# A change to a kernel

A Trainium2 kernel in raw Bass. Each change is traced through the code before it is run; then its result is given, and at the end why.

## The inputs

From the reference program:

~~~python
D_MODEL = 2048
BATCH = 1
SEQ = 256
DEPTH = 1
DEC_BATCH = 8
DEC_SEQ = 4
PAST_LEN = 1024
PAGE_SIZE = 128
HEAD_DIM = 64
MIX_A = D_MODEL // 2
H_A = MIX_A // HEAD_DIM
DIL_GROUPS = ((128, 1), (512, 4), (2048, 16))
WIN_MAX = 2048
N_BUCKETS = 32
MAX_DISTANCE = 2048
MIX_B = D_MODEL - MIX_A
H_B = 4
DV_B = MIX_B // H_B
DK_B = DV_B // 2
KEY_B = H_B * DK_B
GATE_RANK = 16
GATE_TAU = 16.0
GLA_CHUNK = 16
D_FF = ((8 * D_MODEL // 3 + 255) // 256) * 256
CONV_W = 3
EPS = 1e-6
ATTN_SCALE = HEAD_DIM ** -0.5
SPLIT_SIZES = (MIX_A, MIX_A, MIX_A, KEY_B, KEY_B, MIX_B, MIX_B, GATE_RANK)
IN_COLS = sum(SPLIT_SIZES)
kernel_name = 'hybrid_dilated_gla_convffn_step'
_drawn_inputs = setup_inputs
def setup_inputs(seed: int = 0) -> dict:
    key = jax.random.key(seed)
    ks = jax.random.split(key, 25)
    nrm = lambda i, shape, scale: scale * jax.random.normal(ks[i], shape, jnp.float32)
    gain = lambda i, shape: 1.0 + nrm(i, shape, 0.05)
    wbuf = min(WIN_MAX, PAST_LEN)
    return {
        'x_prompt': nrm(0, (BATCH, SEQ, D_MODEL), 1.0),
        'x_sample': nrm(1, (DEC_BATCH, DEC_SEQ, D_MODEL), 1.0),
        'cache_k_win': nrm(2, (DEPTH, DEC_BATCH, wbuf, H_A, HEAD_DIM), 1.0),
        'cache_v_win': nrm(3, (DEPTH, DEC_BATCH, wbuf, H_A, HEAD_DIM), 1.0),
        'state_gla': nrm(4, (DEPTH, DEC_BATCH, H_B, DK_B, DV_B), 1.0),
        'state_conv': nrm(5, (DEPTH, DEC_BATCH, CONV_W - 1, D_FF), 1.0),
        'c_prompt': nrm(6, (BATCH, D_MODEL), 1.0),
        'c_sample': nrm(7, (DEC_BATCH, D_MODEL), 1.0),
        'rel_bias': nrm(8, (N_BUCKETS, H_A), 0.5),
        'norm1_g': gain(9, (DEPTH, D_MODEL)),
        'norm2_g': gain(10, (DEPTH, D_MODEL)),
        'w_ada': nrm(11, (DEPTH, D_MODEL, 6 * D_MODEL), 0.5 * D_MODEL ** -0.5),
        'b_ada': nrm(12, (DEPTH, 6 * D_MODEL), 0.02),
        'w_in': nrm(13, (DEPTH, D_MODEL, IN_COLS), D_MODEL ** -0.5),
        'q_norm_g': gain(14, (DEPTH, HEAD_DIM)),
        'k_norm_g': gain(15, (DEPTH, HEAD_DIM)),
        'w_gate2': nrm(16, (DEPTH, GATE_RANK, KEY_B), GATE_RANK ** -0.5),
        'b_gate2': nrm(17, (DEPTH, KEY_B), 0.1),
        'a_out_g': gain(18, (DEPTH, HEAD_DIM)),
        'gla_out_g': gain(19, (DEPTH, DV_B)),
        'w_out': nrm(20, (DEPTH, D_MODEL, D_MODEL), D_MODEL ** -0.5),
        'w_up': nrm(21, (DEPTH, D_MODEL, 2 * D_FF), D_MODEL ** -0.5),
        'conv_w': nrm(22, (DEPTH, CONV_W, D_FF), CONV_W ** -0.5),
        'conv_b': nrm(23, (DEPTH, D_FF), 0.02),
        'w_down': nrm(24, (DEPTH, D_FF, D_MODEL), D_FF ** -0.5),
    }
def setup_inputs(seed=0):
    import zlib
    import numpy as np
    out = dict(_drawn_inputs(seed))
    spreads = {}
    factors = {'q_norm_g': 5.875, 'a_out_g': 5.344, 'gla_out_g': 8.0, 'conv_b': 27.297}
    for name, (base, spread) in spreads.items():
        noise = np.random.default_rng([zlib.crc32(name.encode()), seed]).standard_normal(out[name].shape)
        drawn = base * np.exp(spread * noise) if base else spread * noise
        out[name] = __import__('jax').numpy.asarray(drawn.astype(out[name].dtype))
    for name, factor in factors.items():
        out[name] = (out[name] * factor).astype(out[name].dtype)
    return out
~~~

## The kernel

This version passes the check below. Parts that the changes do not touch are left out, as marked.

~~~python
import math
from contextlib import ExitStack
import concourse.bass as bass
import numpy as np
from concourse import mybir
F32 = mybir.dt.float32
F32R = mybir.dt.float32r
ACT = mybir.ActivationFunctionType
ALU = mybir.AluOpType
AX_X = mybir.AxisListType.X
P = 128
D = 2048
SEQ = 256
NB, TS = 8, 4
NS = NB * TS
TOK = SEQ + NS
# ... lines 17 to 31 left out
LN_EXP = "natural_log_exp_and_others"
# ... lines 33 to 98 left out
    def step(self, name):
        assert self.names[self.at] == name, (self.names[self.at], name)
        self.at = (self.at + 1) % len(self.names)
        return self.sem, 1
    def upto(self, name, turn=0):
        return self.sem, (turn + 1) * len(self.names) + self.names.index(name) + 1
def build(nc, a, o, bias_rows):
    ctx = ExitStack()
    with ctx:
# ... lines 108 to 121 left out
        proj = sb("proj", [P, 48, TOK])
# ... lines 123 to 145 left out
        ps = ctx.enter_context(nc.psum_tensor("ps", [P, 8, 512], F32))
# ... lines 147 to 152 left out
        projf = proj[:, :, :].rearrange("p n c -> p (n c)")
# ... lines 154 to 242 left out
        used = sem("chunks_used")
        tile_a, tile_v = sem("first_tiles_kept"), sem("second_tiles_kept")
# ... lines 245 to 305 left out
        RG = st("gla_gated", "o")
        RA = st("gla_scalar", "abs", "exp", "ln", "eq", "eqs", "eks", "ekd", "ekds", "dec", "vrows",
                *(f"ki{i}" for i in range(8)), "att_rows", "stp", "os_rows", "sq", "lnr", "rs")
        RS = st("gla_gates", "r0", "r1")
# ... lines 310 to 323 left out
        CH_IN, CH_OUT, CH_UP, CH_DOWN = 0, 96, 128, 304
# ... lines 325 to 350 left out
        UNITS = list(range(24, 40, 2))
        UNITS += [16, 18, 0, 8, 2, 10, 4, 12, 20, 6, 14, 22]
        UNITS += [40, 42, 44, 46]
        ORDER = [0, 1, 4, 5, 2, 3, 6, 7]
        CHUNKS = [(n, 0) for n in (*ORDER, 8, 9)] + [(n, c) for c in range(1, 4) for n in ORDER]
        CHUNKS += [(n, c) for c in range(1, 4) for n in (8, 9)]
        R0, FIRST, SPLIT, TURNED = 20, 10, len(CHUNKS), 32
        CHUNKS += [(n, c) for n in range(10, 24) for c in range(4)]
        def kept(n):
            return CHUNKS.index((n, 3)) + 1 if n < 10 else SPLIT + n - 9
        def kept_tile(tile):
            return kept(UNITS.index(tile))
        def head_at(h):
            return 28 + 8 * h
        def pair_at(p):
            return 63 + 4 * p
# ... lines 367 to 370 left out
        def bank_of(n, t):
            return (2 * n + t) % 3
        LAST = pair_at(PAIRS - 1) + 6
# ... lines 374 to 376 left out
        def in_chunk_of(store, j):
            if j < SPLIT:
# ... lines 379 to 431 left out
        def _(sp):
# ... lines 433 to 445 left out
            def in_load(w):
# ... lines 447 to 451 left out
                if w < SPLIT // 2:
                    e, c = CHUNKS[2 * w]
                    sp.dma_start(slab(slot, 4, 512), w_in[:, 4 * c:4 * c + 4, P * UNITS[e]:P * UNITS[e] + 512]
                                 ).then_inc(full[slot], 16)
                else:
                    half_load(w_in, w % 2, P * UNITS[w // 2], slot)
            def out_half(w):
                n, c = out_chunk(2 * w)
                if w >= 2:
                    sp.wait_ge(lo_done, CH_OUT + 2 * w - 2)
# ... lines 462 to 497 left out
                    for b in range(2):
                        far = a[cache][0][2 * g + b, 0:PAST // 2].rearrange("(a r) h d -> a r (h d)", r=16)[:, 0:TS]
                        sp.dma_start(dst[:, b, :], far).then_inc(landed, 16)
                else:
                    s_ = PAST // 2 + P * (t - 1)
                    near = a[cache][0][2 * g:2 * g + 2, s_:s_ + P].rearrange("b p h d -> p b (h d)")
                    sp.dma_start(dst, near).then_inc(landed, 16)
            def keys(g, t):
                cache_tile("cache_k_win", g, t, key_slab(t), keys_in[t])
            def values(g, t):
                cache_tile("cache_v_win", g, t, value_slab(t), vals_in[t])
            def first_keys(t):
                sp.wait_ge(s0_out, 128)
                sp.wait_ge(raw_used, RAW_OUT - 1 + t)
                keys(0, t)
            asks = [(2 * w - 5.3, in_load, w) for w in range(2, 48)]
            asks += [(ADA_AT[a_ - 4] + 1.2, lead_load, a_) for a_ in range(4, 24)]
            asks += [(LATE_AT[r - 2] + 1.4 if r >= 2 else ADA_AT[20 + r] + 1.2, late_load, r) for r in range(32)]
            asks += [(LATE_AT[30 + t] + 1.4, first_keys, t) for t in range(2)]
            for _, ask, which in sorted(asks, key=lambda ask: ask[0]):
                ask(which)
            sp.wait_ge(lo_done, CH_OUT - 2)
            keys(0, 2)
            sp.wait_ge(lo_done, CH_OUT)
            keys(0, 3)
            keys(0, 4)
            sp.wait_ge(used, CH_OUT + BUFS - 2)
# ... lines 525 to 531 stand in the diff
            for g in range(NB // 2):
                more = g < NB // 2 - 1
                if more:
                    sp.wait_ge(*ST[1].upto("k3", g))
                    keys(g + 1, 0)
                    keys(g + 1, 1)
                    sp.wait_ge(*ST[1].upto("k7", g))
                    keys(g + 1, 2)
                    keys(g + 1, 3)
                else:
                    sp.wait_ge(*ST[1].upto("k7", g))
                    out_half(0)
                if g:
                    sp.wait_ge(*SO.upto("v0", g - 1))
                    for t in range(3):
                        values(g, t)
                    sp.wait_ge(*SO.upto("v", g - 1))
                    for t in range(3, KT):
                        values(g, t)
                if more:
                    sp.wait_ge(*ST[1].upto("k9", g))
                    keys(g + 1, 4)
            sp.wait_ge(*ST[1].upto("k9", 3))
            out_half(1)
            out_half(2)
            last_load(0)
            last_load(1)
# ... lines 559 to 698 left out
        def _(pe):
# ... lines 700 to 741 left out
            def idle_products(bank, n):
                for _ in range(n):
                    mm(ps[:, bank, 0:256], ident, con[:, 0:256], start=True, stop=True)
# ... lines 745 to 757 left out
                              start=(k == 0), stop=(k == KD - 1))
                last.then_inc(raw_used, 1)
            def ada_turn(bank):
                pe.sem_inc(row_turns, 1)
                for n in range(4):
                    last = mm(ps[:, bank, NC9 * n:NC9 * n + NC9], mrow[:, P * n:P * n + P], sum_groups, start=True, stop=True)
                return last
            def early_slab(s):
                i, half = s // 8, s // 4 % 2
                if i and s % 4 == 0:
                    pe.wait_ge(*AA.upto("rows_b" if half else "rows_a", i - 1))
                place, slot, landed = ada_home(s)
                pe.wait_ge((full, first_in, lead_in)[place][slot], landed)
                ada_slab(7 if half else 3, s, slab(slot, 4, 512) if place == 0 else (first_rows, lead_rows)[place - 1][slot])
            def early_turn(i, half):
                pe.wait_ge(*AA.upto("rows_b" if half else "rows_a", i))
                if half == 0:
                    pe.wait_ge(*AV.upto("mod", i - 1))
                ada_turn(6 if half else 5).then_inc(*AT.step("turn_b" if half else "turn_a"))
            idle_products(6, 6)
            for k in range(8):
                x_turns(k)
                if k == 5:
                    condition_turns()
            vectors()
            for k in range(8, KD):
                x_turns(k)
# ... lines 785 to 790 stand in the diff
            for s in range(5, 7):
                early_slab(s)
            idle_products(3, 3)
            early_slab(7)
            idle_products(3, 1)
            early_turn(0, 1)
            idle_products(7, 8)
            def three(out, w_hi, w_lo, x_hi, x_lo, start, stop):
                mm(out, w_hi, x_hi, start=start, stop=False)
                mm(out, w_hi, x_lo, start=False, stop=False)
                return mm(out, w_lo, x_hi, start=False, stop=stop)
            def late_ada(r):
                G = r // KD
                slot, landed = late_slab(r)
                if r == 0:
                    pe.wait_ge(*AA.upto("rows_a", 3))
                if r % KD == 0:
                    pe.wait_ge(*BS.upto(*late("rows", G - 1)))
                    pe.wait_ge(*BV.upto(*late("mod", G - 1)))
                pe.wait_ge(full[slot], landed)
                tile_slab(3, r % KD, ring[:, slot, 0:D])
            def last_slab(z):
                spare, at, landed = last_home(z)
                pe.wait_ge(gate_in[at] if spare else full[at], landed)
                tile_slab(5 + z // KD, z % KD, gate_rows[:, at, :] if spare else ring[:, at, 0:D])
            def late_turn(G):
                pe.wait_ge(*BS.upto(*late("rows", G)))
# ... lines 818 to 836 left out
            def in_chunk(j):
# ... lines 838 to 843 left out
                if j < SPLIT:
                    for t in range(2):
                        if j >= TURNED:
                            pe.wait_ge(tile_a if t else tile_v, j - 1 + t)
                        elif j >= 2:
                            pe.wait_ge(tile_v if t else tile_a, j - 1)
# ... lines 850 to 853 left out
                elif c == 0:
                    for t in range(2):
                        pe.wait_ge(tile_a if t else tile_v, kept(n) - 1 - (1 - t))
                        for k in range(4):
                            last = product(bank_of(n, t), k, t, k == 0, False)
                else:
                    for k in range(4):
                        for t in range(2):
                            last = product(bank_of(n, t), k, t, False, c + k == 6)
# ... lines 863 to 886 left out
            def head(h, r):
# ... lines 888 to 892 left out
                if r == 2:
                    pe.wait_ge(*RN.upto("o1", h - 1))
                    n = UNITS.index(32 + 2 * h)
                    pe.wait_ge(tile_a, kept(n))
                    pe.wait_ge(tile_v, kept(n))
                    for t in range(2):
                        for e in range(2):
                            turn(ps[:, 5, 256 * t + P * e:256 * t + P * e + P], proj[:, 32 + 2 * h + e, P * t:P * t + P],
                                 ident)
                    for e in range(2):
                        last = turn(ps[0:NS, 6, P * e:P * e + P], proj[:, 32 + 2 * h + e, SEQ:TOK], ident)
                    last.then_inc(*RT.step("vrows"))
                if r == 4:
# ... lines 906 to 909 left out
                    if h == 0:
                        pe.wait_ge(tile_v, TURNED)
# ... lines 912 to 952 left out
            def pair(p, r):
# ... lines 954 to 959 left out
                if r == 2:
                    pe.wait_ge(*TV.upto("k", p))
                    pe.wait_ge(*TA.upto("probT", p - 1))
                    pe.wait_ge(tile_a, kept_tile(16 + 2 * (p // 2)))
                    pe.wait_ge(tile_v, kept_tile(16 + 2 * (p // 2)))
                    for g, src in enumerate((qkst[:, 1, :], proj[:, 16 + p, :])):
# ... lines 966 to 986 left out
                    for t in range(2):
                        for e in range(2):
                            h = slice(HD * e, HD * e + HD)
                            last = mm(ps[h, 4, P * t:SEQ], vrows[:, t, h], probT[:, e, SEQ * t:SEQ + P * t],
                                      start=(t == 0), stop=(t == 1))
                    last.then_inc(*TT.step("out"))
            pe.wait_ge(*PV_.upto("bias_s"))
            pe.wait_ge(*NM[0].upto("ms"))
            for j in range(LAST):
                if j < CH_OUT:
                    in_chunk(j)
                if j == 25:
                    gate_rank()
                if j - 1 in ADA_AT[3::4]:
                    half = ADA_AT[3::4].index(j - 1)
                    early_turn(1 + half // 2, half % 2)
                if j - 1 in LATE_AT[KD - 1::KD]:
                    late_turn(LATE_AT.index(j - 1) // KD)
                for s in range(24):
                    if ADA_AT[s] == j:
                        early_slab(8 + s)
                for r in range(32):
                    if LATE_AT[r] == j:
                        late_ada(r)
                for h in range(H_B):
                    head(h, j - head_at(h))
                for p in range(PAIRS):
                    pair(p, j - pair_at(p))
            pe.wait_ge(*TO.upto("out", PAIRS - 1))
            def key_turns(g, n):
                for t in {0: (0, 1), 4: (2, 3), 8: (4,)}.get(n, ()):
                    pe.wait_ge(keys_in[t], arrived(t, g))
                for e in range(2):
                    pe.wait_ge(*SK[e].upto(f"k{(n - 2) % 10}", g if n >= 2 else g - 1))
                    for q, (i, t, j) in enumerate(key_unit(n, e)):
                        c = P * head_pair(i, j)
                        last = turn(ps[:, 2 * (n % 2) + e, P * q:P * q + P], key_slab(t)[:, i // 2, c:c + P], ident)
                    last.then_inc(*ST[e].step(f"k{n}"))
            def query(g, i, j):
                return qd[g % 2][:, 32 * (4 * i + j):32 * (4 * i + j) + 32]
            def scores(g, n):
                if n == 0:
                    pe.wait_ge(*SQ.upto("qd", g))
                    pe.wait_ge(*SV.upto("biased", g - 1))
                for e in range(2):
                    pe.wait_ge(*SK[e].upto(f"k{n}", g))
                if n < 8:
                    for i in range(4):
                        last = mm(ps[32 * i:32 * i + 32, 4, 256 * (n // 4):256 * (n // 4) + 256], query(g, i, n % 4),
                                  kcT[:, (2 * g + n) % 4, 256 * i:256 * i + 256], start=(n % 4 == 0), stop=(n % 4 == 3))
                else:
                    for j in (2 * (n - 8), 2 * (n - 8) + 1):
                        for i in range(4):
                            c = 512 * (j % 2) + P * i
                            last = mm(ps[32 * i:32 * i + 32, 5, 0:P], query(g, i, j), kcT[:, (2 * g + n) % 4, c:c + P],
                                      start=(j == 0), stop=(j == 3))
                last.then_inc(*SB.step(f"s{n}"))
            def new_scores(g):
# ... lines 1045 to 1090 left out
            def head_sums(n):
# ... lines 1092 to 1094 left out
                for k in range(4):
                    last = mm(ps[:, 4 + k, 0:TOK], halves, proj[:, 8 + 4 * n + k, :], start=True, stop=True)
                last.then_inc(*OT.step(f"sums{n}"))
            def out_product(m, ks=range(4)):
                n, c = out_chunk(m)
                pe.wait_ge(lo_done, CH_OUT + m + 1)
# ... lines 1101 to 1158 left out
            def up_turn(i, par):
# ... lines 1160 to 1165 left out
                if i == 0:
                    idle_products(2, 2)
# ... lines 1168 to 1229 left out
        def _(act):
# ... lines 1231 to 1233 left out
            for s_ in (PA_, *NA, *NH, AA, BS, GA, TA, SA, SK[0], RA, RS, OG, OA, FA, DA):
                act.sem_inc(s_.sem, len(s_.names))
            act.wait_ge(c_in, 32)
            f(crow, crow, ACT.Silu).then_inc(*PA_.step("silu_c"))
            act.preload_act_table_set(LN_EXP)
# ... lines 1239 to 1258 left out
            def norm_hi(j):
                for k in range(4):
                    t = 4 * j + k
                    act.wait_ge(*NG[0].upto(f"r{k}", j))
                    f(hhi[:, t, :], hraw[:, t, :], ACT.Copy).then_inc(*NH[0].step(f"h{k}"))
            def norm2_hi(j):
                act.wait_ge(*NG[1].upto("s", j))
                f(hhi[:, 4 * j:4 * j + 4, SEQ:TOK], hraw[:, 4 * j:4 * j + 4, SEQ:TOK], ACT.Copy).then_inc(*NH[1].step("hs"))
# ... lines 1267 to 1271 left out
            def hi(i, j, slabs, chunks, turn=16, n=CHUNK, loads=None):
# ... lines 1273 to 1275 left out
                f(whi[:, j % BUFS, 0:n], ring[:, s % SLOTS, n * (j % 2):n * (j % 2) + n],
                  ACT.Copy).then_inc(hi_done, 1)
            def in_hi(j):
# ... lines 1279 to 1281 left out
                rows = slab(slot, 4, 512) if j < SPLIT else slab(slot, 8, 256)
                f(whi[:, j % BUFS, :].rearrange("p (k c) -> p k c", k=4), in_chunk_of(rows, j),
                  ACT.Copy).then_inc(hi_done, 1)
            def late_rows(G):
                act.wait_ge(raw_used, RAW_ADA2 + KD * G + KD)
                act.wait_ge(*BT.upto(*late("turn", G - 1)))
                if G == 0:
                    act.wait_ge(*AT.upto("turn_b", 3))
                f(mrow[:, :], ps[:, (3, 3, 5, 6)[G], :], ACT.Copy).then_inc(*BS.step(f"rows{G % 2}"))
            def spent(i, chunks, j):
                act.wait_ge(used, i * 16 + (chunks + BUFS + j))
            def ada_rows(i, half):
                act.wait_ge(raw_used, 8 * i + 4 * half + 4)
                act.wait_ge(*AT.upto("turn_a" if half else "turn_b", i - 1 + half))
                f(mrow[:, :], ps[:, 7 if half else 3, :], ACT.Copy).then_inc(*AA.step("rows_b" if half else "rows_a"))
            norm_squares()
            root(0, roots)
            ada_rows(0, 0)
            ada_rows(0, 1)
            in_hi(0)
            norm_hi(0)
            for j in range(1, 4):
                in_hi(j)
            def early_copy(j):
                act.wait_ge(used, CH_IN + BUFS + j + 1)
                act.wait_ge(*PV_.upto("bias_s"))
                f(proj[:, UNITS[CHUNKS[j][0]], :], ps[:, early_banks(j)[0], 0:TOK], ACT.Copy).then_inc(tile_a, 1)
            def tile_copy(n):
                act.wait_ge(used, CH_IN + BUFS + 4 * n + 4)
                if n == R0:
# ... lines 1312 to 1325 stand in the diff
                    act.wait_ge(*RT.upto(f"att{c - 4}", h))
                n = 32 * (c + 1)
                f(ki[c % 4][:, 0:n], cum[:, 0:n], ACT.Exp, scale=-1 / TAU,
                  bias=rb[:, c:c + 1]).then_inc(*RA.step(f"ki{c}"))
            def head(h, r):
                if r == 1:
                    act.wait_ge(*RV.upto("z", h))
                    f(ex, zb, ACT.Abs).then_inc(*RA.step("abs"))
                    act.wait_ge(*RA.upto("abs", h))
                    f(ex, ex, ACT.Exp, scale=-1.0).then_inc(*RA.step("exp"))
                    act.wait_ge(*RA.upto("exp", h))
                    f(ex, ex, ACT.Ln, bias=1.0).then_inc(*RA.step("ln"))
                if r == 3:
                    act.wait_ge(*RV.upto("dd", h))
                    f(qp, qp, ACT.Exp, scale=1 / TAU).then_inc(*RA.step("eq"))
                    f(qe, cums, ACT.Exp, scale=1 / TAU).then_inc(*RA.step("eqs"))
                    f(ke, cums, ACT.Exp, scale=-1 / TAU).then_inc(*RA.step("eks"))
                    f(kd[:, 0:SEQ], cum, ACT.Exp, scale=-1 / TAU, bias=rb[:, 8:9]).then_inc(*RA.step("ekd"))
                    f(kd[:, SEQ:TOK], kd[:, SEQ:TOK], ACT.Exp, scale=1 / TAU).then_inc(*RA.step("ekds"))
                    f(dec, cums.rearrange("p (b t) -> p b t", t=TS)[:, :, TS - 1], ACT.Exp,
                      scale=1 / TAU).then_inc(*RA.step("dec"))
                    act.wait_ge(*RT.upto("vrows", h))
                    f(vbr[:, 0:2, :].rearrange("p t c -> p (t c)"), ps[:, 5, :], ACT.Copy)
# ... lines 1349 to 1357 stand in the diff
                if r == 6:
                    act.wait_ge(*RT.upto("state", h))
                    if h:
                        act.wait_ge(stp_out, 16 * h)
                    f(stp, ps[:, 4, 0:DV], ACT.Copy).then_inc(*RA.step("stp"))
                    act.wait_ge(*RT.upto("os_rows", h))
                    f(os_rows, ps[:, 5, :].rearrange("p (n c) -> p n c", n=2), ACT.Copy).then_inc(*RA.step("os_rows"))
                if r == 7:
                    act.wait_ge(*RT.upto("o", h))
                    for e in range(2):
                        last = f(sqo[:, e, :], ps[:, 5 + e, 0:TOK], ACT.Square)
                    last.then_inc(*RA.step("sq"))
                if r == 9:
                    act.wait_ge(*RN.upto("ms", h))
                    f(rso, rso, ACT.Ln).then_inc(*RA.step("lnr"))
                    act.wait_ge(*RA.upto("lnr", h))
                    f(rso, rso, ACT.Exp, scale=-0.5).then_inc(*RA.step("rs"))
            def pair(p, r):
                if r == 1:
                    act.wait_ge(*TV.upto("ms", p))
                    f(rsqk, rsqk, ACT.Ln).then_inc(*TA.step("ln"))
                    act.wait_ge(*TA.upto("ln", p))
                    f(rsqk, rsqk, ACT.Exp, scale=-0.5).then_inc(*TA.step("rs"))
                if r == 3:
                    act.wait_ge(*TV.upto("max", p))
                    for e in range(2):
                        for q in range(2):
                            part = prob[:, e, P * q:P * q + P * (q + 1)]
                            c = 2 * e + q
                            last = f(part, part, ACT.Exp, bias=stat[:, c:c + 1], accum_out=stat[:, 4 + c:5 + c])
                    last.then_inc(*TA.step("exp"))
                if r == 5:
                    act.wait_ge(*TT.upto("probT", p))
                    act.wait_ge(*TT.upto("out", p - 1))
                    f(probT, ps[:, 6:8, 0:384], ACT.Copy).then_inc(*TA.step("probT"))
# ... lines 1393 to 1404 stand in the diff
                    late_rows(LATE_AT.index(j - 1) // KD)
                if j == 26:
                    act.wait_ge(*GT.upto("done"))
                    f(glrT, ps[:, 5, 0:TOK], ACT.Copy).then_inc(*GA.step("rows"))
                if j - 1 in ADA_AT[3::4]:
                    half = ADA_AT[3::4].index(j - 1)
                    ada_rows(1 + half // 2, half % 2)
                if j - 2 in ADA_AT[7::8]:
                    norm_hi(1 + ADA_AT[7::8].index(j - 2))
                for h in range(H_B):
# ... lines 1415 to 1428 stand in the diff
                act.wait_ge(full[slot], landed)
                if m == 0:
                    act.wait_ge(used, CH_OUT + BUFS)
                elif m < 3:
                    act.wait_ge(*SB.upto(f"s{5 + 2 * m}", NB // 2 - 1))
                else:
                    act.wait_ge(used, CH_OUT + BUFS + {3: 1, 4: 2, 5: 2, 6: 4, 7: 4}.get(m, m - BUFS + 1))
                w, i = out_parts(m)[0]
                f(w[:, i, :], ring[:, slot, CHUNK * (m % 2):CHUNK * (m % 2) + CHUNK], ACT.Copy).then_inc(hi_done, 1)
            def softmax(g):
                act.wait_ge(*SV.upto("max", g))
                f(sc, sc, ACT.Exp, bias=stat[:, 0:1], accum_out=stat[:, 1:2]).then_inc(*SA.step("exp"))
            def probabilities(g):
                act.wait_ge(*SO.upto("probT", g))
                act.wait_ge(*SO.upto("v", g - 1))
                f(sT[:, 0:4, :].rearrange("p t c -> p (t c)"), ps[:, 6, :], ACT.Copy)
                f(sT[:, 4, :], ps[:, 7, 0:P], ACT.Copy)
                f(sT[0:NS, 5, :], ps[0:NS, 7, P:2 * P], ACT.Copy).then_inc(*SA.step("probT"))
            def output(g):
                act.wait_ge(*SO.upto("v", g))
                act.wait_ge(*SO.upto("oT", g - 1))
                f(orow, ps[:, 7, :], ACT.Copy).then_inc(*SA.step("orow"))
            for g in range(NB // 2):
                for n in range(4):
                    key_copy(g, n)
                if g:
                    softmax(g - 1)
# ... lines 1456 to 1476 left out
            for n in range(2):
                f(proj[:, 8 + 4 * n:12 + 4 * n, :], proj[:, 4 * n:4 * n + 4, :], ACT.Square).then_inc(*OA.step(f"sq{n}"))
            out_hi(3)
            def head_roots(n):
                m = proj[:, 8 + 4 * n:12 + 4 * n, :]
# ... lines 1482 to 1485 left out
            def head_hi(n):
                act.wait_ge(*OV.upto(f"done{n}"))
                f(hhi[:, 4 * n:4 * n + 4, :], proj[:, 4 * n:4 * n + 4, :], ACT.Copy).then_inc(*OA.step(f"hi{n}"))
# ... lines 1489 to 1507 left out
            act.preload_act_table_set("silu_and_others")
# ... lines 1509 to 1513 left out
            def act_parts(c, wait):
                act.wait_ge(used, wait)
                for k0, at, m in pieces(*KCH[c]):
                    last = f(hhi[:, at:at + m, :], actT[:, k0:k0 + m, :], ACT.Copy)
                last.then_inc(act_hi, 1)
            def up_turn(i, split, end=False):
# ... lines 1520 to 1522 left out
                def gate(n):
                    spent(i, CH_UP, 8 * n + 4)
                    act.wait_ge(*FV.upto("last", i - 1))
                    f(gpad[:, 2 * n:2 * n + 2, 2:2 + SEQ], ps[:, 0:2, 0:SEQ], ACT.Copy)
                    f(gpad[:, 2 * n:2 * n + 2, 2 + SEQ:GW].rearrange("p n (b t) -> p n b t", t=6)[:, :, :, 2:6],
                      ps[:, 0:2, SEQ:TOK].rearrange("p n (b t) -> p n b t", t=TS),
                      ACT.Copy).then_inc(*FA.step(f"g{n}"))
                def silu(n):
                    act.wait_ge(*FV.upto(f"conv{n}", i))
                    f(cv, cv, ACT.Silu).then_inc(*FA.step(f"silu{n}"))
                his(split, 6)
                gate(0)
# ... lines 1535 to 1539 left out
                gate(1)
# ... lines 1541 to 1550 left out
                f(crows, ps[0:18, 5, :], ACT.Copy).then_inc(*FA.step("rows"))
            for i in range(11):
                up_turn(i, LEAD if i else 4, i == 10)
            def down_hi(i, j):
# ... lines 1555 to 1561 left out
                f(whi[:, jj % BUFS, 0:n], ring[:, s % SLOTS, CHUNK * kc:CHUNK * kc + n],
                  ACT.Copy).then_inc(hi_done, 1)
            def out_rows(i):
                for t in range(3):
# ... lines 1566 to 1571 left out
                    f(yrow[t], ps[0:m, 4 + t, :], ACT.Copy).then_inc(*DA.step(f"r{t}"))
            def last_rows():
                act.wait_ge(y_out, 144)
                act.wait_ge(*DT.upto("t0", 3))
                f(yrow[0], ps[:, 4, :], ACT.Copy).then_inc(first_row_out, 1)
                act.wait_ge(*DT.upto("t2", 3))
                f(yrow[2], ps[0:NS, 6, :], ACT.Copy).then_inc(third_row_out, 1)
# ... lines 1579 to 1594 left out
        def _(dve):
            v = nc.vector
            for s_ in (PV_, *NM, *NG, *NS_, NP, *NL, AV, BV, TQ, TV, TO, SQ, SV, SU, SK[1], RV, RN, RG, OL, OV, UV, NQ, NX, FV, FZ, DV_):
# ... lines 1598 to 1631 left out
            def out_lo(m):
                slot = out_slab(m // 2)[0]
                (w_hi, i_hi), (w_lo, i_lo) = out_parts(m)
                dve.wait_ge(hi_done, CH_OUT + m + 1)
# ... lines 1636 to 1745 left out
            def in_lo(j):
                slot = in_slab(j // 2)[0]
                rows = slab(slot, 4, 512) if j < SPLIT else slab(slot, 8, 256)
# ... lines 1749 to 1773 left out
            def early_copy(j):
                dve.wait_ge(used, CH_IN + BUFS + j + 1)
                n, c = CHUNKS[j]
                for t in range(2):
                    tile, bank = UNITS[n] + t, early_banks(j)[t]
                    if j < FIRST:
                        if t:
                            v.tensor_copy(proj[:, tile, :], ps[:, bank, 0:TOK]).then_inc(tile_v, 1)
                    else:
                        dve.wait_ge(tile_v if t else tile_a, max(FIRST, CHUNKS.index((n, c - 1)) + 1))
                        v.tensor_tensor(proj[:, tile, :], ps[:, bank, 0:TOK], proj[:, tile, :],
                                        ALU.add).then_inc(tile_v if t else tile_a, 1)
            def tile_copy(n):
                dve.wait_ge(used, CH_IN + BUFS + 4 * n + 4)
                if n == 22:
                    dve.wait_ge(*TS_.upto("sums", PAIRS - 1))
                v.tensor_copy(proj[:, UNITS[n] + 1, :], ps[:, bank_of(n, 1), 0:TOK]).then_inc(tile_v, 1)
            cum = cumz[:, 1:1 + TOK]
            def keep_ones():
                kept = keep_g[:, SEQ:TOK].rearrange("p (b t) -> p b t", t=TS)
# ... lines 1794 to 1796 left out
                v.memset(kept[:, :, 1:TS], 1.0)
                v.memset(kept[:, :, 0:1], 0.0).then_inc(*FZ.step("keep"))
            def head(h, r):
                qb, kb = proj[:, 24 + h, :], proj[:, 28 + h, :]
# ... lines 1801 to 1833 left out
                if r == 4:
                    sd = DK ** -0.5
                    dve.wait_ge(*RA.upto("dec", h))
                    dve.wait_ge(tile_a, kept(2 + h // 2))
                    dve.wait_ge(tile_v, kept(2 + h // 2))
# ... lines 1839 to 1886 left out
                if r == 10:
                    dve.wait_ge(*RA.upto("rs", h))
                    for e in range(2):
                        v.scalar_tensor_tensor(out=proj[:, 32 + 2 * h + e, :], in0=ps[:, 5 + e, 0:TOK],
                                               scalar=small[:, GO + e:GO + e + 1], in1=rso, op0=ALU.mult,
                                               op1=ALU.mult).then_inc(*RN.step(f"o{e}"))
            def gate(n):
                h = n - R0
                dve.wait_ge(*RS.upto(f"r{n % 2}", h // 2))
                out = proj[:, 40 + 2 * h:42 + 2 * h, :]
                v.tensor_tensor(out, out, proj[:, 32 + 2 * h:34 + 2 * h, :], ALU.mult).then_inc(*RG.step("o"))
            pg = proj[:, :, :].rearrange("p (g n) c -> p g n c", n=8)
            def pair(p, r):
                if r == 0:
                    dve.wait_ge(tile_a, kept_tile(8 + 2 * (p // 2)))
                    dve.wait_ge(tile_v, kept_tile(8 + 2 * (p // 2)))
# ... lines 1903 to 1908 left out
                if r == 2:
                    dve.wait_ge(*TA.upto("rs", p))
                    for g, (out, name) in enumerate(((q_back[:, ::-1], "q"), (qkst[:, 1, :], "k"))):
                        v.scalar_tensor_tensor(
                            out=out, in0=proj[:, p + 8 * g, :],
# ... lines 1914 to 1927 left out
                                                      op1=ALU.add)
                    last.then_inc(*TV.step("biased"))
                    dve.wait_ge(*TV.upto("biased", p))
                    for e in range(2):
                        for q in range(2):
                            c = 2 * e + q
                            last = v.tensor_reduce(out=stat[:, c:c + 1], in_=prob[:, e, P * q:P * q + P * (q + 1)],
                                                   axis=AX_X, op=ALU.max, negate=True)
                    last.then_inc(*TV.step("max"))
                    dve.wait_ge(*TT.upto("kv_rows", p))
                    for g, (dst, dst_s, name) in enumerate(((krows, krows_s, "krows"), (vrows, vrows_s, "vrows"))):
                        dve.wait_ge(kv_stored, p + 1)
                        v.tensor_copy(dst, ps[:, 6 + g, 0:256].rearrange("p (t c) -> p t c", t=2))
                        v.tensor_copy(dst_s, ps[0:NS, 6 + g, 256:384]).then_inc(*TV.step(name))
                    dve.wait_ge(*TA.upto("exp", p))
                    v.reciprocal(stat[:, 8:12], stat[:, 4:8]).then_inc(*TV.step("recip"))
                    dve.wait_ge(*TV.upto("recip", p))
                    for e in range(2):
                        for q in range(2):
                            c = 2 * e + q
                            part = prob[:, e, P * q:P * q + P * (q + 1)]
                            last = v.tensor_scalar(part, part, stat[:, 8 + c:9 + c], None, ALU.mult)
                    last.then_inc(*TV.step("norm"))
                if r == 6:
                    dve.wait_ge(*TT.upto("out", p))
                    v.tensor_copy(proj[:, p, 0:SEQ], ps[:, 4, 0:SEQ]).then_inc(*TO.step("out"))
# ... lines 1954 to 1964 stand in the diff
                    mod(i)
                    norm_group(i)
# ... lines 1967 to 1983 stand in the diff
            dve.wait_ge(*FZ.upto("zero_qd"))
            def queries(g):
                if g >= 2:
                    dve.wait_ge(*SB.upto("s9", g - 2))
                for e in range(2):
                    h = slice(HD * e, HD * e + HD)
                    for i in range(4):
                        src = qS[h, :, bass.ds(g * 8 + TS * (i // 2), TS)].rearrange("p (j u r) t -> p u j r t", j=2, u=2)
                        last = v.tensor_copy(qd_blocks(qd[g % 2], h, 128 * i + TS * e), src[:, i % 2])
                last.then_inc(*SQ.step("qd"))
            def key_copy(g, n):
                dve.wait_ge(*ST[1].upto(f"k{n}", g))
                dve.wait_ge(*SB.upto(f"s{(n - 4) % 10}", g if n >= 4 else g - 1))
                v.tensor_copy(kcT[:, (2 * g + n) % 4, 512:1024], ps[:, 2 * (n % 2) + 1, :]).then_inc(*SK[1].step(f"k{n}"))
            def gated_lo(k):
                rows = slice(8 + 2 * k, 10 + 2 * k)
                dve.wait_ge(*OG.upto(f"h{k}"))
                v.tensor_tensor(hlo[:, rows, :], proj[:, 40 + 2 * k:42 + 2 * k, :], hhi[:, rows, :].bitcast(F32),
                                ALU.subtract).then_inc(*OL.step(f"l{k}"))
            def maxima(g):
                dve.wait_ge(*SB.upto("s9", g))
                dve.wait_ge(*SO.upto("probT", g - 1))
                sd = HD ** -0.5
                for out, src, bias in ((sc[:, 0:512], ps[:, 4, :], bias_s[:, 0:512]),
                                       (sc[:, 512:CK], ps[:, 5, 0:P], bias_s[:, 512:CK]),
                                       (sc[:, CK:CK + NS], ps[:, 5, P:P + NS], bias_s[:, g * NS + CK:g * NS + CK + NS])):
# ... lines 2010 to 2019 left out
            def output(g):
                dve.wait_ge(*SO.upto("oT", g))
                for e in range(2):
                    h = slice(HD * e, HD * e + HD)
                    for i in range(4):
                        dst = proj[h, 0:8, bass.ds(g * 8 + (SEQ + TS * (i // 2)), TS)].rearrange(
# ... lines 2026 to 2056 left out
            def head_means(n):
                dve.wait_ge(*OT.upto(f"sums{n}"))
                v.tensor_scalar(proj[:, 8 + 4 * n:12 + 4 * n, :], ps[:, 4:8, 0:TOK], 1 / HD, EPS, ALU.mult,
                                ALU.add).then_inc(*OV.step(f"ms{n}"))
            def head_done(n):
                k = slice(4 * n, 4 * n + 4)
                dve.wait_ge(*OA.upto(f"rs{n}"))
                v.scalar_tensor_tensor(out=proj[:, k, :], in0=proj[:, k, :], scalar=small[:, AO:AO + 1],
                                       in1=proj[:, 8 + 4 * n:12 + 4 * n, :], op0=ALU.mult,
                                       op1=ALU.mult).then_inc(*OV.step(f"done{n}"))
            def head_lo(n):
                k = slice(4 * n, 4 * n + 4)
                dve.wait_ge(*OA.upto(f"hi{n}"))
                v.tensor_tensor(hlo[:, k, :], proj[:, k, :], hhi[:, k, :].bitcast(F32),
# ... lines 2071 to 2083 left out
            def gated(gate, tile, psum, out, steps, n, i, end=False):
                tmp = tmp_s[:, 64 * (n % 2):64 * (n % 2) + 64]
                ts = tmp.rearrange("p (n b t) -> p n b t", n=2, b=NB)
                gs = modT[:, bass.ds(tile + gate, 2), 1:NC9].rearrange("p n (b a) -> p n b a", a=1)
                v.tensor_tensor(ts, psum[:, :, SEQ:TOK].rearrange("p n (b t) -> p n b t", t=TS),
                                gs.to_broadcast([P, 2, NB, TS]), ALU.mult).then_inc(*steps.step(f"s{n}"))
                for m in range(2):
                    last = v.scalar_tensor_tensor(
                        out=out(m)[:, 0:SEQ], in0=psum[:, m, 0:SEQ],
                        scalar=modT[:, bass.ds(tile + (gate + m), 1), 0:1].rearrange("p a b -> p (a b)"),
# ... lines 2094 to 2102 left out
            def out_tiles(n):
                dve.wait_ge(used, CH_OUT + BUFS + out_end(n))
# ... lines 2105 to 2145 left out
            def up_turn(i, split, end=False):
# ... lines 2147 to 2167 left out
                def gate(n):
                    spent(i, CH_UP, 8 * n + 8)
                    dve.wait_ge(*FA.upto(f"silu{n}", i))
                    dst = actT[:, bass.ds(i * 4 + 2 * n, 2), :]
                    v.tensor_tensor(dst[:, :, 0:SEQ], ps[:, 2:4, 0:SEQ], cv[:, :, 0:SEQ], ALU.mult)
                    v.tensor_tensor(dst[:, :, SEQ:TOK].rearrange("p n (b t) -> p n b t", t=TS),
                                    ps[:, 2:4, SEQ:TOK].rearrange("p n (b t) -> p n b t", t=TS),
                                    samples_of(cv, 2 + SEQ), ALU.mult).then_inc(*FV.step(f"act{n}"))
# ... lines 2176 to 2181 left out
                gate(0)
# ... lines 2183 to 2194 left out
                gate(1)
# ... lines 2196 to 2261 left out
~~~

## The check

Each version is built for the chip and then run in the instruction-level simulator with its race detector on. The run must end, and the outputs must be finite and agree with the reference within bounds. A version can fail by a data race, a semaphore race, a deadlock, NaN or inf, wrong values, a read of memory that it has not written, or a refusal by the build. The simulator fills memory that was never written with NaN and refuses most reads of bytes that still belong to an earlier tile. The race detector takes semaphore waits and drains, with what follows from them, as order. Queue order serves between TensorE's matmuls and transposes, except in the row-tile case below; on another engine it does not order a compute instruction's write after an earlier compute instruction's read, whatever the distance. It also counts as data races, when nothing orders them, two engines on one PSUM bank and 32-partition quadrant, reads included; two matmuls from different row tiles of one tiling mode into one bank and quadrant; and two Pool instructions in which different Q7 cores both read or both write the same 16 partitions, the cores being counted from each operand's start partition. A wait on an engine's compute instruction covers its earlier compute instructions. Most reads of SBUF or PSUM bytes last written under another tensor's name are refused, padding included.

## Change 1, to the kernel above

~~~diff
--- before.py
+++ after.py
@@ -525,7 +525,7 @@
             for t in range(3):
                 values(0, t)
             sp.wait_ge(*TO.upto("out", PAIRS - 1))
-            sp.wait_ge(*RG.upto("o", 3))
+            sp.wait_ge(*RG.upto("o", 2))
             sp.wait_ge(k_out, 256)
             for t in range(3, KT):
                 values(0, t)
@@ -785,6 +785,7 @@
             for s in range(4):
                 early_slab(s)
             norm_roots()
+            idle_products(6, 8)
             early_slab(4)
             biases()
             early_turn(0, 0)
@@ -1312,14 +1313,13 @@
                     act.wait_ge(*RN.upto("o1", H_B - 1))
                 if n == 22:
                     act.wait_ge(*TS_.upto("sums", PAIRS - 1))
-                f(proj[:, UNITS[n], :], ps[:, bank_of(n, 0), 0:TOK],
-                  ACT.Silu if n >= R0 else ACT.Copy).then_inc(tile_a, 1)
-                if n >= R0:
-                    act.wait_ge(tile_v, kept(n))
-                    second = proj[:, UNITS[n] + 1, :]
-                    f(second, second, ACT.Silu).then_inc(*RS.step(f"r{n % 2}"))
-                    if n < 23:
-                        act.preload_act_table_set(LN_EXP)
+                f(proj[:, UNITS[n], :], ps[:, bank_of(n, 0), 0:TOK], ACT.Copy).then_inc(tile_a, 1)
+            def gate_silu(n):
+                act.wait_ge(tile_a, kept(n))
+                act.wait_ge(tile_v, kept(n))
+                both = proj[:, UNITS[n]:UNITS[n] + 2, :]
+                f(both, both, ACT.Silu).then_inc(*RS.step(f"r{n % 2}"))
+                act.preload_act_table_set(LN_EXP)
             cum, cums = cumz[:, 1:1 + SEQ], cumz[:, 1 + SEQ:1 + TOK]
             def scaled(h, c):
                 if c >= 4:
@@ -1349,9 +1349,6 @@
                     for g in range(4):
                         f(v_parts[32 * g:32 * g + 32], ps[0:NS, 6, 0:256], ACT.Copy)
                     f(vbr[0:NS, 2, :], ps[0:NS, 6, 0:256], ACT.Copy).then_inc(*RA.step("vrows"))
-                if r == 4:
-                    for c in range(4):
-                        scaled(h, c)
                 if r == 5:
                     act.wait_ge(*RT.upto("att7", h))
                     f(att_rows, ps[:, 7, 0:384], ACT.Copy).then_inc(*RA.step("att_rows"))
@@ -1393,12 +1390,13 @@
             for j in range(1, LAST):
                 if j <= FIRST:
                     early_copy(j - 1)
-                if j > SPLIT and j % 4 == 0 and j <= CH_OUT:
+                gates_now = j % 4 == 0 and j // 4 > R0
+                if j > SPLIT and j % 4 == 0 and not gates_now:
                     tile_copy(j // 4 - 1)
                 for h in range(H_B):
-                    if j == head_at(h) + 5:
-                        for c in range(4, 8):
-                            scaled(h, c)
+                    if j - head_at(h) in (4, 5):
+                        for c in range(4):
+                            scaled(h, 4 * (j - head_at(h) - 4) + c)
                 if j + 3 < CH_OUT:
                     in_hi(j + 3)
                 if j - 1 in LATE_AT[KD - 1::KD]:
@@ -1415,14 +1413,17 @@
                     head(h, j - head_at(h))
                 for p in range(PAIRS):
                     pair(p, j - pair_at(p))
-            act.preload_act_table_set(LN_EXP)
+                    if gates_now and j == pair_at(p) + 5:
+                        tile_copy(j // 4 - 1)
+                if gates_now and j < CH_OUT:
+                    gate_silu(j // 4 - 1)
+            gate_silu(23)
             def key_copy(g, n):
                 act.wait_ge(*ST[0].upto(f"k{n}", g))
                 act.wait_ge(*SB.upto(f"s{(n - 4) % 10}", g if n >= 4 else g - 1))
                 f(kcT[:, (2 * g + n) % 4, 0:512], ps[:, 2 * (n % 2), :], ACT.Copy).then_inc(*SK[0].step(f"k{n}"))
             def gated_hi(k):
-                if k == 0:
-                    act.wait_ge(*RG.upto("o", 3))
+                act.wait_ge(*RG.upto("o", k))
                 f(hhi[:, 8 + 2 * k:10 + 2 * k, :], proj[:, 40 + 2 * k:42 + 2 * k, :], ACT.Copy).then_inc(*OG.step(f"h{k}"))
             def out_hi(m):
                 slot, landed = out_slab(m // 2)
@@ -1954,11 +1955,11 @@
             for j in range(1, LAST + 1):
                 if j <= SPLIT:
                     early_copy(j - 1)
-                elif j % 4 == 0 and j <= CH_OUT:
+                elif j % 4 == 0 and j // 4 <= R0:
                     tile_copy(j // 4 - 1)
                 for h in range(H_B):
-                    if j == head_at(h) + 5:
-                        head(h, 5)
+                    if j - head_at(h) in (4, 5):
+                        head(h, j - head_at(h))
                 if j - 2 in ADA_AT[7::8]:
                     i = 1 + ADA_AT[7::8].index(j - 2)
                     dve.wait_ge(*AT.upto("turn_b", i))
@@ -1967,17 +1968,20 @@
                     norm_tiles(i)
                 if j + 3 < CH_OUT:
                     in_lo(j + 3)
+                if j % 4 == 0 and j // 4 > R0:
+                    tile_copy(j // 4 - 1)
                 if j == 28:
                     keep_ones()
                 if j - 2 in LATE_AT[KD - 1::KD]:
                     late_mod(LATE_AT.index(j - 2) // KD)
                 for h in range(H_B):
-                    if j != head_at(h) + 5:
+                    if j - head_at(h) not in (4, 5):
                         head(h, j - head_at(h))
                 for p in range(PAIRS):
                     pair(p, j - pair_at(p))
-                if j % 4 == 1 and j // 4 > R0:
+                if j % 4 == 2 and j // 4 > R0:
                     gate(j // 4 - 1)
+            gate(23)
             dve.wait_ge(*PV_.upto("bias_s"))
             dve.wait_ge(*TT.upto("kv_rows", PAIRS - 1))
             v.memset(projf[:, kv0:kv0 + 1024], 0.0).then_inc(*FZ.step("zero_qd"))
~~~

### Trace

**1. Diff, in order.**
- SP: the wait before `values(0, 3..)` drops from `RG "o",3` to `RG "o",2`.
- PE prologue: `idle_products(6, 8)`, eight matmuls into bank 6, columns 0:256.
- ACT `tile_copy`: plain Copy for all n. A new `gate_silu(n)` runs Silu on both tiles, steps `RS` and preloads LN_EXP.
- ACT `head`: r==4 `scaled` removed.
- ACT loop: `gates_now`; `scaled` for r 4 and 5 goes before `in_hi`.
- ACT loop end: gate `tile_copy` inside the pair loop, `gate_silu` after it, `gate_silu(23)` after the loop. `gated_hi(k)` waits `"o",k`.
- DVE loop: `head(h,4)` before `in_lo`; gate-tile copies after `in_lo`; `gate` at j%4==2; `gate(23)` after the loop.

**2. Constants.** SPLIT = 10+24+6 = 40. Units 20..23 are tiles 40, 42, 44, 46. With 8 pairs, `pair_at(7)` = 91 and LAST = 97. PE and ACT run j to 96, DVE to 97. `kept(n)` is 31+n for n≥10, so kept(20)=51 and kept(23)=54.

**3. Is each tile copied exactly once?** ACT, not `gates_now`: j=44 gives n=10, through j=80, n=19. `gates_now` holds at j=84, 88, 92, 96. `pair_at(p)+5` = 68+4p, which gives p=4, 5, 6, 7, so n=20..23 each once. DVE: `j // 4 <= R0` covers n=10..19; the second site gives j=84..96, n=20..23. The tile counts match.

**4. Silu order and RS.** `gate_silu` runs at j=84, 88, 92 (`j < CH_OUT`), then 23 after the loop. Steps are r0, r1, r0, r1, which satisfies the assertion in `step`. It waits `tile_a` and `tile_v` at kept(n), so both Copy writes land before the in-place read, ACT's own included. DVE's `gate` runs at j=86, 90, 94 and after the loop, waiting `RS r{n%2}` at turn h//2: r0/0, r1/0, r0/1, r1/1. Each matches its producer. The operand is SBUF, three-dimensional, fp32, and legal for ACT.

**5. Tables.** Silu comes after the whole pair loop in its iteration, and `preload_act_table_set(LN_EXP)` follows. The next Ln or Exp is in a later iteration or in `softmax`. The last call replaces the deleted preload after the loop. Copy is in every set, as the Trainium skill says of cheap filler functions in its ScalarE page.

**6. Can the later ACT copy deadlock PE?** PE's `in_chunk(84)` is n=21, c=0. t=0 goes to bank 42%3=0 and waits `tile_v` ≥ 50, reached at j=80. t=1 goes to bank 1 and waits `tile_a` ≥ 51, ACT's `tile_copy(20)`. That copy now follows `pair(4,5)`, which waits `TT probT,4` and `TT out,3`. If PE issued probT at its r==5, it would come after `in_chunk(84)` and a cycle would close. PE's r condition for probT is left out. PE ends at j=96, so pair 7 must do everything by r=5, including `out`, which consumes ACT's r==5 copy. ACT does exp at r==3, and DVE's norm follows that exp. This staging fits probT at r==4, j=83, ahead of `in_chunk(84)`, but the printed lines do not prove it. `out,3` is at j=80 at the latest.

**7. The rest of that ACT iteration.** `pair(5,1)` waits `TV ms,5`. Its PE part may sit behind `in_chunk(84)`, but `tile_copy(20)` precedes `pair(5,1)` in the p loop, so PE is released. At n=22, j=92, the copy waits `TS_ sums,7`. The old code put that wait at the same j with `in_chunk(92)` needing the same copy, so sums must be issued by PE at j=91. It comes no later now. Middle trip j=88: `pair(5,5)`, copy 21, then `pair(6,1)`. Last trip j=96: `in_chunk` has ended, so nothing on PE needs copy 23.

**8. DVE copies after `in_lo`.** At j=84 `in_lo(87)` needs ACT's `in_hi(87)`, which sits before ACT's pair loop. `in_hi` runs four chunks at the start, so buffer reuse looks back at least to chunk 83. `in_lo`'s own waits are partly left out, but nothing printed makes chunk 87's preparation depend on chunk 84.

**9. The moved `scaled` calls.** For c<4 there is no explicit wait, but `dd` was awaited in r==3 on ACT, and reuse of `ki` after the previous head is covered by ACT's earlier `RT att7` wait in r==5. For c≥4 `RT att{c-4}` still applies. The removed block held no waits of its own. RA order dec, vrows, ki0..ki7, att_rows is preserved.

**10. DVE `head(h,4)` before `in_lo`.** h=0 gives j=32. It waits `RA dec` from ACT at j=31. kept(2) = 10+16+4+1 = 31, reached by DVE's early copies, which run first in each j. Part of r==4 is left out. PE at j needs chunk j, prepared at j−3, so delaying `in_lo(j+3)` does not block it. Heads are 8 apart, so no other head's r 4 or 5 shares this j.

**11. `gated_hi(k)` on `"o",k`.** It reads tiles 40+2k and 41+2k, exactly the output of `gate(20+k)`. `RG` has one name, so the value is k+2, and one DVE semaphore counts the gates in order. The old wait for all four is not needed for this data.

**12. SP on `"o",2`.** `TO out,7` is issued at j=97, after gate(22) at 94, so the new wait adds little. gate(23) may still be reading tiles 38–39 while slabs 3 and 4 land. Is that a race? It is one only if those slabs reach columns 38·288=10944 and beyond, or tiles 46–47. `value_slab` is left out, so overlap is not shown. The `k_out` wait suggests that part of this space is the key rows.

**13. Idle matmuls in bank 6.** A reader of bank 6 still at work would conflict, since two engines on one bank and quadrant collide, as the Trainium skill's PSUM page states. The bodies of `norm_roots`, `vectors` and `biases` are left out. `early_turn(0, 1)` writes bank 6 soon after, printing only a `rows_b` wait; the same bank serves `idle_products(6, 6)` at the start. The operands `ident` and `con` were used before.

**14. After the loop.** DVE's gate(23) waits for ACT's `gate_silu(23)`, which waits `tile_v` 54 from DVE at j=96. No cycle. The qd memset follows, and PE's `scores` still waits `SQ qd`.

**15. Weighing.** No fault follows from the printed lines. The riskiest new access is ACT's in-place Silu over two engines' writes, closed by `act.wait_ge(tile_v, kept(n))` with its `tile_a` partner. The open risks are the weaker RG wait (a race), bank 6 (a race) and probT's stage (a deadlock). The forecast is a pass.

Verdict before the run: it passes the check (chance of passing: 69 in 100).

### Result

The version failed with a data race.

~~~text
PsumBankConflict: PSUM bank conflict (core 0): PE WRITE(ps) and the earlier Activation READ(ps) both use PSUM bank 1, partitions 0-31, and nothing orders them: the earlier instruction is Activation instruction #337 and engine PE is only synchronized with Activation instructions through #336.
Prior Instruction I-14161 : ACT Activation wait:S[chunks_used]>=100 out=[dt.float32@proj_set+13248:[[13824, 128], [1, 288]]] in=[dt.float32@ps_set+512:[[4096, 128], [1, 288]], 0, 1, 0] func=ActivationFunctionType.Copy  update:S[first_tiles_kept]++1
Current Instruction I-4543 :  PE Matmult wait:S[sample_key_copies1]>=9 out=[dt.float32@ps_set+512:[[4096, 128], [1, 128]]] in=[dt.float32@con_set:[[817, 128], [1, 128]], dt.float32@ring_set+3072:[[11264, 128], [1, 128]]] start_tensor_calc=True stop_tensor_calc=True is_transpose=True tile_size=(128, 128) tile_position=(0, 0) 
~~~

## Trying a fix

The current instruction is PE's transpose into bank 1, behind `sample_key_copies1` >= 9: `key_turns(0, 0)` with e=1. The prior one is Activation #337, reading bank 1 and writing 13248 = 46·288, so it is `tile_copy(23)`, with `bank_of(23, 0)` = 46%3 = 1. The change moved that copy behind `pair(7, 5)`. PE's `TO.upto("out", PAIRS - 1)` reaches ACT through `out` only up to the `probT` copy, #336; formerly the bank copy came earlier. Step 7's claim that nothing on PE needs copy 23 overlooks this reuse. PE needs the copy's completion before its first key turns: `tile_a` >= `kept(23)` = 54, from 40 early plus 14 later copies. Waiting there keeps the moved copy. The other half, in bank 2, is copied by DVE at j=96, before `out` at j=97, and is covered.

~~~diff
--- before.py
+++ after.py
@@ -1015,4 +1015,5 @@
                     pair(p, j - pair_at(p))
             pe.wait_ge(*TO.upto("out", PAIRS - 1))
+            pe.wait_ge(tile_a, kept(23))
             def key_turns(g, n):
                 for t in {0: (0, 1), 4: (2, 3), 8: (4,)}.get(n, ()):
~~~

The new wait follows the increment carried by `tile_copy(23)` itself, so every later PE write to bank 1 comes after ACT's read. That copy needs only finished products and `pair(7, 5)`, whose PE parts were already issued, so no cycle closes. The count of 54 is exact. What remains is a fault hidden behind this one: SP's weaker `RG` wait may let value slabs land under `gate(23)`, whose layout is left out. Chance of passing: 80 in 100.

The patched version passed the check.

The run confirms that the added wait on `tile_a` removes the report and uncovers no second one; the patched version was not run on a chip. The patch cures the fault: it waits for the very copy that reads bank 1 and leaves every line of change 1 in place. It gives up only the overlap of PE's first key turns with that copy. The weaker `RG` wait that the forecast doubted drew no report.

## Why change 1 failed

The deciding rule is that two engines on one PSUM bank and quadrant must be ordered, reads included. It stands in the check's text and in the Trainium skill's PSUM page. Before the change, `tile_copy(23)` came ahead of ACT's `probT` copy at j = 96, so the `TO` wait covered it. The page makes an actual overlap a hardware error with wrong data, so a chip is exposed; whether the two overlap there was not run.

The trace in hindsight. Step 7 went wrong: "`in_chunk` has ended, so nothing on PE needs copy 23." It looked only for a consumer inside the chunk loop and did not ask which PE instruction next writes that bank. The printed `key_turns` starts in banks 0 and 1 without a wait on any tile copy. Computing `bank_of(23, 0)` and following `TO "out"` back to ACT would have pointed to the race. PE's own wait on the `probT` copy of pair 7 is in lines left out; that the chain ends there is read from the report's #336 and from ACT's printed order, in which the `probT` copy comes directly before `tile_copy(23)`.

Step 3 settled that each tile is copied once, but not what the old position before `pair` had protected. Step 14 examined the code after the loop for a cycle and for `qd`, and passed over PE's first writes. Step 15's "No fault follows from the printed lines" was therefore false, and none of the open risks it listed was this one.

The weaker `RG` wait (step 12), bank 6 (step 13) and the `probT` stage (step 6) are unchanged in the patched version. The check reported nothing on them there.

To carry over. When a PSUM access moves later past another instruction on its engine, find the next access of another engine, read or write, to that bank and quadrant, including code after the loop. Check that its wait chain reaches the new place of the moved access, and discount the preset counts of semaphores.
